# A change to a kernel

A Trainium2 kernel in Tile. Each change is traced through the code before it is run; then its result is given, and at the end why.

## The inputs

From the reference program:

~~~python
D_MODEL = 1024
BATCH = 1
SEQ = 1024
DEPTH = 1
HEAD_DIM = 64
D_MIX = D_MODEL
D_A = (3 * D_MIX) // 8
D_B = (D_MIX - D_A) // 2
D_C = D_MIX - D_A - D_B
H_A = D_A // HEAD_DIM
H_B = D_B // HEAD_DIM
H_C = D_C // HEAD_DIM
DECAY_LORA = 64
AAA_LORA = 64
N_SHIFT = 3 * D_A + DECAY_LORA + AAA_LORA
N_IN = N_SHIFT + 3 * D_B + 3 * D_C + H_C + D_MIX
BLOCK = 128
NORM_EPS = 1e-6
GN_EPS = 64e-5
kernel_name = "hybrid_rwkv7_stickbreak_fox"
_drawn_inputs = setup_inputs
def setup_inputs(seed: int = 0) -> dict:
    key = jax.random.key(seed)
    ks = jax.random.split(key, 17)
    nrm = jax.random.normal
    f32 = jnp.float32
    return {
        "x": nrm(ks[0], (BATCH, SEQ, D_MODEL), f32),
        "norm_w": 1.0 + 0.02 * nrm(ks[1], (DEPTH, D_MODEL), f32),
        "w_in": nrm(ks[2], (DEPTH, D_MODEL, N_IN), f32) * D_MODEL ** -0.5,
        "b_f": jax.random.uniform(ks[3], (DEPTH, H_C), f32, 1.0, 4.0),
        "mu": jax.random.uniform(ks[4], (DEPTH, N_SHIFT), f32),
        "w0": jax.random.uniform(ks[5], (DEPTH, D_A), f32, -6.0, 1.0),
        "w_up": 0.1 * nrm(ks[6], (DEPTH, DECAY_LORA, D_A), f32),
        "a0": 0.1 * nrm(ks[7], (DEPTH, D_A), f32),
        "a_up": 0.1 * nrm(ks[8], (DEPTH, AAA_LORA, D_A), f32),
        "k_k": 0.85 + 0.05 * nrm(ks[9], (DEPTH, D_A), f32),
        "k_a": 1.0 + 0.05 * nrm(ks[10], (DEPTH, D_A), f32),
        "r_k": 0.1 * nrm(ks[11], (DEPTH, H_A, HEAD_DIM), f32),
        "ln_x_w": 1.0 + 0.02 * nrm(ks[12], (DEPTH, D_A), f32),
        "ln_x_b": 0.02 * nrm(ks[13], (DEPTH, D_A), f32),
        "w_out": nrm(ks[14], (DEPTH, D_MIX, D_MODEL), f32) * D_MIX ** -0.5,
        "final_norm_w": 1.0 + 0.02 * nrm(ks[15], (D_MODEL,), f32),
    }
def setup_inputs(seed=0):
    import zlib
    import numpy as np
    out = dict(_drawn_inputs(seed))
    spreads = {}
    factors = {'norm_w': 3.166,
     'w_up': 4.334,
     'a0': 4.499,
     'k_k': 15.81,
     'k_a': 3.338,
     'ln_x_w': 51.194,
     'ln_x_b': 49.148,
     'final_norm_w': 8.168}
    for name, (base, spread) in spreads.items():
        noise = np.random.default_rng([zlib.crc32(name.encode()), seed]).standard_normal(out[name].shape)
        drawn = base * np.exp(spread * noise) if base else spread * noise
        out[name] = __import__('jax').numpy.asarray(drawn.astype(out[name].dtype))
    for name, factor in factors.items():
        out[name] = (out[name] * factor).astype(out[name].dtype)
    return out
~~~

## The kernel

This version passes the check below. Parts that the changes do not touch are left out, as marked.

~~~python
import math
from contextlib import ExitStack
import concourse.bass as bass
import concourse.tile as tile
from concourse import mybir
from concourse.masks import make_identity
from concourse._compat import with_exitstack
F32 = mybir.dt.float32
F32R = mybir.dt.float32r
BF16 = mybir.dt.bfloat16
I32 = mybir.dt.int32
AF = mybir.ActivationFunctionType
ALU = mybir.AluOpType
PSUM = bass.MemoryType.PSUM
DRAM = bass.MemoryType.DRAM
P = 128
S = 1024
D = 1024
KT = D // P
HD = 64
D_A, D_B, D_C = 384, 320, 320
NORM_EPS = 1e-6
GN_EPS = 64e-5
C = 64
NCH = S // C
# ... lines 26 to 29 left out
C_F, C_G = 3200, 3205
Y_TILES = [
    [(0, 128)], [(128, 128)], [(256, 128)],
    [(384, 128)], [(512, 128)], [(704, 128)], [(832, 128)],
    [(640, 64), (960, 64)],
]
# ... lines 36 to 42 stand in the diff
def pieces(cols):
    out = []
    for s, n in cols:
        if out and out[-1][0] + out[-1][1] == s:
            out[-1] = (out[-1][0], out[-1][1] + n)
        else:
            out.append((s, n))
    return out
def raw(ap):
    return ap.bitcast(F32)
@with_exitstack
def hybrid_trunk(ctx, tc, x, norm_w, w_in, b_f, mu, w0, w_up, a0, a_up, k_k, k_a,
                 r_k, ln_x_w, ln_x_b, w_out, final_norm_w, out, dbg=None):
    nc = tc.nc
    x2, out2 = x[0], out[0]
    dbg = dbg or {}
    cst = ctx.enter_context(tc.tile_pool(name="cst", bufs=1))
    hp = ctx.enter_context(tc.tile_pool(name="hp", bufs=1))
    wp = ctx.enter_context(tc.tile_pool(name="wp", bufs=2))
    yp = ctx.enter_context(tc.tile_pool(name="yp", bufs=1))
    stg = ctx.enter_context(tc.tile_pool(name="stg", bufs=2))
    dr = ctx.enter_context(tc.tile_pool(name="dr", bufs=1, space=DRAM))
    pj = ctx.enter_context(tc.tile_pool(name="pj", bufs=2, space=PSUM))
    ident = cst.tile([P, P], F32, name="ident")
    make_identity(nc, ident)
    identb = cst.tile([P, P], BF16, name="identb")
    nc.vector.tensor_copy(identb[:], ident[:])
    mtmp = cst.tile([P, P], F32, name="mtmp")
    amask = {}
    for kind, op_base in (("b", 0), ("c", 1)):
# ... lines 73 to 76 left out
        amask[kind] = cst.tile([P, P], BF16, name=f"amask_{kind}")
        nc.vector.tensor_copy(amask[kind][:], mtmp[:])
    gmask = cst.tile([P, 2 * C], F32, name="gmask")
    nc.gpsimd.memset(gmask[:], 1.0)
    for half in range(2):
        for inc in range(2):
# ... lines 83 to 89 stand in the diff
    blk = cst.tile([P, P], F32, name="blk")
    for t in (blk2, blk):
        nc.gpsimd.memset(t[:], 0.0)
# ... lines 93 to 98 stand in the diff
        nc.vector.tensor_scalar(t.bitcast(I32), v.bitcast(I32), 1, None, ALU.logical_shift_right)
        nc.vector.tensor_scalar(yv.bitcast(I32), t.bitcast(I32), -1.0, float(0x5F3759DF),
                                ALU.mult, ALU.add)
        for it in range(4):
            nc.vector.tensor_tensor(t, yv, yv, ALU.mult)
            nc.vector.scalar_tensor_tensor(t, t, -0.5, v, ALU.mult, ALU.mult)
            nc.vector.scalar_tensor_tensor(v if it == 3 else yv, t, 1.5, yv, ALU.add, ALU.mult)
# ... lines 106 to 108 left out
    at = 0
# ... lines 110 to 123 left out
    def col(name, j):
        return vec[:, vcol[name] + j:vcol[name] + j + 1]
    hh = [hp.tile([P, S], F32R, name=f"hh{k}") for k in range(KT)]
    hl = [hp.tile([P, S], F32R, name=f"hl{k}") for k in range(KT)]
    with tc.tile_pool(name="xs", bufs=4) as xsp, \
            tc.tile_pool(name="px", bufs=2, space=PSUM) as px:
# ... lines 130 to 132 left out
        for half in range(2):
            xn = []
            for i in range(4):
                tok = half * 4 + i
                xt = xsp.tile([P, D], F32, name="xt")
                nc.sync.dma_start(xt[:], x2[tok * P:(tok + 1) * P, :])
                junk = xsp.tile([P, D], F32, name="xjunk", bufs=1)
# ... lines 140 to 147 stand in the diff
                pt = px.tile([P, 512], F32, name="pt", tag="px")
                for i in range(4):
                    nc.tensor.transpose(pt[:, i * P:(i + 1) * P], xn[i][:, k * P:(k + 1) * P],
                                        ident[:])
                sl = slice(half * 512, half * 512 + 512)
                nc.scalar.activation(hh[k][:, sl], pt[:], AF.Copy, scale=col("norm_w", k))
                nc.vector.scalar_tensor_tensor(hl[k][:, sl], pt[:], col("norm_w", k),
                                               raw(hh[k][:, sl]), ALU.mult, ALU.subtract)
    om = cst.tile([P, 13], F32, name="om")
    nc.vector.tensor_scalar(om[:, 0:10], vec[:, vcol["mu"]:vcol["mu"] + 10], -1.0, 1.0,
                            ALU.mult, ALU.add)
    nc.vector.tensor_scalar(om[:, 10:13], vec[:, vcol["k_a"]:vcol["k_a"] + 3], -1.0, 1.0,
                            ALU.mult, ALU.add)
    wv = w_in[0].rearrange("(k p) n -> p k n", p=P)
    def load_w(src, cols):
        n = sum(c[1] for c in cols)
        wr = wp.tile([P, KT, P], F32, name="wr", tag="wr")
        at = 0
# ... lines 166 to 168 left out
        wh = wp.tile([P, KT, P], F32R, name="wh", tag="wh")
        wl = wp.tile([P, KT, P], F32R, name="wl", tag="wl")
# ... lines 171 to 173 left out
    def proj_t(cols, evac):
        n = sum(c[1] for c in cols)
        wh, wl = load_w(wv, cols)
        for half in range(2):
            sl = slice(half * 512, half * 512 + 512)
            ps = pj.tile([P, 512], F32, name="ps", tag="pj")
            for k in range(KT):
                nc.tensor.matmul(ps[:n, :], wh[:, k, :n], hh[k][:, sl], start=(k == 0), stop=False)
                nc.tensor.matmul(ps[:n, :], wh[:, k, :n], hl[k][:, sl], start=False, stop=False)
                nc.tensor.matmul(ps[:n, :], wl[:, k, :n], hh[k][:, sl], start=False,
                                 stop=(k == KT - 1))
            evac(half, ps)
# ... lines 186 to 189 left out
    cd = dr.tile([5, S], F32, name="cd")
    def split_evac(dst):
        def evac(half, ps):
            sl = slice(half * 512, half * 512 + 512)
            th = stg.tile([P, 512], F32R, name="th")
            tl = stg.tile([P, 512], F32R, name="tl")
            nc.scalar.copy(th[:], ps[:])
            nc.vector.tensor_tensor(tl[:], ps[:], raw(th[:]), ALU.subtract)
            for h in range(2):
                hs = slice(h * HD, (h + 1) * HD)
                nc.sync.dma_start(dst[h, 0, :, sl], raw(th[hs, :]))
                nc.sync.dma_start(dst[h, 1, :, sl], raw(tl[hs, :]))
        return evac
    def v_evac(dst):
        def evac(half, ps):
            tv = stg.tile([P, 512], F32, name="tv", bufs=1)
            nc.scalar.copy(tv[:], ps[:])
            pt = pj.tile([P, 512], F32, name="ptv", tag="pj")
            for i in range(4):
                nc.tensor.transpose(pt[:, i * P:(i + 1) * P], tv[:, i * P:(i + 1) * P], ident[:])
            tn = stg.tile([P, 512], F32, name="tn", bufs=1)
            nc.vector.tensor_copy(tn[:], pt[:])
            nc.sync.dma_start(dst[half * 512:half * 512 + 512].rearrange("(i p) c -> p i c", p=P),
                              tn[:].rearrange("p (i c) -> p i c", c=P))
        return evac
    cend = cst.tile([5, 1], F32, name="cend")
    def f_evac(half, ps):
        sl = slice(half * 512, half * 512 + 512)
# ... lines 218 to 224 left out
        nc.vector.tensor_tensor_scan(lf[:], lf[:], lt[:], 0.0 if half == 0 else cend[:],
                                     ALU.add, ALU.subtract)
        nc.vector.tensor_copy(cend[:], lf[:, 511:512])
        nc.vector.tensor_scalar_mul(lt[:], lf[:], -8.0)
        nc.sync.dma_start(cd[:, sl], lt[:])
    def qkv(m):
        cols = lambda w: [(head_cols(w, *hd), HD) for hd in ATT[m]]
# ... lines 232 to 239 stand in the diff
        pc = rctx.enter_context(tc.tile_pool(name="pc", bufs=2, space=PSUM))
        pm = rctx.enter_context(tc.tile_pool(name="pm", bufs=1, space=PSUM))
        def shifted(j, dst):
            m = col("mu", j)
            carry = rk.tile([P, 1], F32, name="carry", bufs=2)
            def evac(half, ps):
                o = half * 512
                nc.scalar.activation(dst[:, o:o + 512], ps[:], AF.Copy, scale=om[:, j:j + 1])
                nc.vector.scalar_tensor_tensor(dst[:, o + 1:o + 512], ps[:, 0:511], m,
                                               dst[:, o + 1:o + 512], ALU.mult, ALU.add)
                if half == 0:
                    nc.vector.tensor_scalar_mul(carry[:], ps[:, 511:512], m)
                else:
                    nc.vector.tensor_tensor(dst[:, o:o + 1], dst[:, o:o + 1], carry[:], ALU.add)
            proj_t([(j * P, P)], evac)
# ... lines 255 to 271 stand in the diff
            for half in range(2):
                sl = slice(half * 512, half * 512 + 512)
                ps = pm.tile([P, 512], F32, name="ps", tag="pm", bufs=1)
                nc.tensor.matmul(ps[:], wlora[0:64, p * P:(p + 1) * P], lo[0:64, sl],
                                 start=True, stop=True)
                nc.scalar.activation(L[:, half * 8:half * 8 + 8, 1:], c3(ps[:]), AF.Sigmoid,
                                     bias=col("w0", p))
                ps = pm.tile([P, 512], F32, name="ps", tag="pm", bufs=1)
# ... lines 280 to 289 stand in the diff
            nc.vector.tensor_tensor(fdec[:, 0:NCH - 1], fdec[:, 0:NCH - 1], L[:, 1:NCH, C // 2],
                                    ALU.add)
            Lm = rk.tile([P, NCH], F32, name="Lm")
            nc.vector.tensor_copy(Lm[:], L[:, :, C // 2])
            nc.vector.tensor_tensor(L[:], L[:], Lm[:].unsqueeze(2).to_broadcast([P, NCH, C + 1]),
                                    ALU.subtract)
            E1 = rk.tile([P, NCH, C + 1], F32, name="E1")
            nc.scalar.activation(E1[:], L[:], AF.Exp, scale=-QDEC)
# ... lines 298 to 351 stand in the diff
                ws = list(range(4 * g, min(4 * g + 4, NCH + 1)))
                ps = pm.tile([P, 512], F32, name="ps", tag="pm", bufs=1)
                for i, w in enumerate(ws):
                    nc.tensor.transpose(ps[:, i * P:(i + 1) * P], xv[:, w * C:w * C + P], ident[:])
                pv4 = ps[:].rearrange("p (w c) -> p w c", c=P)
                ev = [w for w in ws if w < NCH]
# ... lines 358 to 371 left out
            GA = rk.tile([P, NCH, 2, C], F32, name="GA")
            GR = rk.tile([P, NCH, 2, C], F32, name="GR")
            for g in range(NCH // 4):
                for h in range(2):
                    hs = slice(h * HD, (h + 1) * HD)
                    ps = pg.tile([P, 512], F32, name="ps", tag="pg")
# ... lines 378 to 384 left out
                    for i, G in enumerate((GA, GR)):
                        nc.vector.tensor_tensor(
                            G[:, 4 * g:4 * g + 4, h, :], p4[:, :, i, :],
                            gmask[:, i * C:(i + 1) * C].unsqueeze(1).to_broadcast([P, 4, C]),
                            ALU.mult)
            BKn = BK[:].rearrange("p c a t -> p c (a t)")
            for g in range(NCH // 4):
                ps = pm.tile([P, 512], F32, name="ps", tag="pm", bufs=1)
                for i in range(4):
# ... lines 394 to 410 stand in the diff
                n = H32 - 1 - s
                tmp = LT2[:, 0:s, 0:n]
                nc.vector.tensor_tensor(tmp, LT[:, 0:s, s:s + 1].to_broadcast([64, s, n]),
                                        LT[:, s:s + 1, s + 1:].to_broadcast([64, s, n]), ALU.mult)
                nc.vector.tensor_tensor(LT[:, 0:s, s + 1:], LT[:, 0:s, s + 1:], tmp, ALU.add)
# ... lines 416 to 430 stand in the diff
                    r0 = h * HD
                    nc.tensor.matmul(q1[r0 + H32:r0 + C, c, :], GA[r0:r0 + H32, c, h, H32:],
                                     T1[r0:r0 + H32, c, :], start=True, stop=True)
            for h in range(2):
                r0 = h * HD + H32
                nc.scalar.copy(T1[r0:r0 + H32], q1[r0:r0 + H32])
            q2 = pg.tile([P, NCH, H32], F32, name="q2", tag="pg")
            for c in range(NCH):
# ... lines 439 to 461 stand in the diff
                else:
                    px_ = pc.tile([P, C], F32, name="px_", tag="pc")
                    for h in range(2):
                        hs = slice(h * HD, (h + 1) * HD)
                        nc.tensor.matmul(px_[hs, :], AR[hs, c, 0, :], st[hs, :], start=True, stop=True)
                    Xt = rk.tile([P, C], F32, name="Xt", bufs=2)
                    nc.vector.tensor_tensor(Xt[:], px_[:], Z[:, c, :], ALU.add)
                    X = Xt[:]
# ... lines 470 to 476 stand in the diff
                    pst = pc.tile([P, C], F32, name="pst", tag="pc")
                    for h in range(2):
                        hs = slice(h * HD, (h + 1) * HD)
                        nc.tensor.matmul(pst[hs, :], BKn[:, c, hs], UV[:, c, h, :],
                                         start=True, stop=True)
                    sn = rk.tile([P, C], F32, name="sn", bufs=3)
# ... lines 483 to 489 left out
                for h in range(2):
                    hs = slice(h * HD, (h + 1) * HD)
                    if c > 0:
                        nc.tensor.matmul(yt[hs, c % 8, :], st[hs, :], AR[hs, c, 1, :],
                                         start=True, stop=False)
                    nc.tensor.matmul(yt[hs, c % 8, :], UV[:, c, h, :], GR[:, c, h, :],
                                     start=(c == 0), stop=True)
                if c < NCH - 1:
# ... lines 498 to 529 stand in the diff
            for z in range(2):
                zs = slice(z * HD, (z + 1) * HD)
                nc.sync.dma_start(raw(KS[zs]), kd[m][:, z].rearrange("h c t -> c h t"))
            for hl_ in range(2):
                for z in range(2):
                    zs = slice(z * HD, (z + 1) * HD)
                    nc.sync.dma_start(raw(QS[zs, :, hl_, :]), qd[m][:, hl_].rearrange("h c t -> c h t"))
            nc.sync.dma_start(VS[:], vd[m][:].rearrange("(j p) c -> p j c", p=P))
# ... lines 538 to 657 stand in the diff
def kernel(**inputs):
    import numpy as _np
    import concourse.bacc as _bacc
    import concourse.tile as _tile
# ... lines 662 to 665 left out
    for name in _INS:
        a = _np.ascontiguousarray(inputs[name])
        arrays[f"in_{name}_dram"] = a
        args.append(nc.dram_tensor(f"in_{name}_dram", a.shape, _mybir.dt.from_np(a.dtype),
                                   kind="ExternalInput").ap())
    for i, (shape, dtype) in enumerate(_OUTS):
        dt = _mybir.dt.from_np(_np.dtype(dtype))
        args.append(nc.dram_tensor(f"out_{i}_dram", shape, dt, kind="ExternalOutput").ap())
# ... lines 674 to 678 left out
~~~

## The check

Each version is built for the chip and then run in the instruction-level simulator with its race detector on. The run must end, and the outputs must be finite and agree with the reference within bounds. A version can fail by a data race, a semaphore race, a deadlock, NaN or inf, wrong values, a read of memory that it has not written, or a refusal by the build. The simulator fills memory that was never written with NaN and refuses most reads of bytes that still belong to an earlier tile. Tile gives a tile its slot at its first write; tiles of one tag take their slots in the order in which the code first writes them, while other ready work may be reordered; a deadlock over slots is found when the kernel is built.

## Change 1, to the kernel above

~~~diff
--- before.py
+++ after.py
@@ -36,7 +36,7 @@
 ATT = {3: (("b", 0), ("b", 1)), 4: (("b", 2), ("b", 3)),
        5: (("c", 0), ("c", 1)), 6: (("c", 2), ("c", 3)),
        7: (("b", 4), ("c", 4))}
-ATT_ORDER = [3, 5, 4, 6, 7]
+ATT_ORDER = [3, 4, 7, 5, 6]
 def head_cols(which, kind, h):
     base = {"q": (C_QB, C_QC), "k": (C_KB, C_KC), "v": (C_VB, C_VC)}[which]
     return (base[0] if kind == "b" else base[1]) + h * HD
@@ -83,7 +83,7 @@
             g = gmask[half * C:(half + 1) * C, inc * C:(inc + 1) * C]
             nc.gpsimd.affine_select(out=g, in_=g, compare_op=ALU.is_gt, fill=0.0,
                                     base=inc, pattern=[[1, C]], channel_multiplier=-1)
-    smask = cst.tile([P, NCH, C + 1], F32, name="smask")
+    smask = cst.tile([P, NCH // 2, C + 1], F32, name="smask")
     nc.gpsimd.memset(smask[:], 1.0)
     nc.gpsimd.memset(smask[:, :, 0:1], 0.0)
     blk2 = cst.tile([P, 2], F32, name="blk2")
@@ -93,6 +93,8 @@
     for h in range(2):
         nc.gpsimd.memset(blk2[h * HD:(h + 1) * HD, h:h + 1], 1.0)
         nc.gpsimd.memset(blk[h * HD:(h + 1) * HD, h * HD:(h + 1) * HD], 1.0)
+    epsc = cst.tile([P, 1], F32, name="epsc")
+    nc.gpsimd.memset(epsc[:], NORM_EPS)
     nsc = cst.tile([P, 3, 16], F32, name="nsc")
     def rsqrt(v, n, scr=None):
         yv, t = nsc[:, 0, :n], nsc[:, 1, :n]
@@ -140,8 +142,8 @@
                 ss = xsp.tile([P, 1], F32, name="xss")
                 nc.scalar.activation(junk[:], xt[:], AF.Square, accum_out=ss[:])
                 rs = xsp.tile([P, 1], F32, name="xrs")
-                nc.vector.tensor_scalar(rs[:], ss[:], 1.0 / D, NORM_EPS, ALU.mult, ALU.add)
-                rsqrt(rs[:], 1)
+                nc.scalar.activation(rs[:], ss[:], AF.Sqrt, bias=epsc[:], scale=1.0 / D)
+                nc.vector.reciprocal(rs[:], rs[:])
                 nc.vector.tensor_scalar_mul(xt[:], xt[:], rs[:])
                 xn.append(xt)
             for k in range(KT):
@@ -232,8 +234,19 @@
         proj_t(cols("q"), split_evac(qd[m]))
         proj_t(cols("k"), split_evac(kd[m]))
         proj_t(cols("v"), v_evac(vd[m]))
-    fillers = [lambda: qkv(ATT_ORDER[0]), lambda: proj_t([(C_F, 5)], f_evac)]
-    fillers += [lambda m=m: qkv(m) for m in ATT_ORDER[1:]]
+    def silu_evac(m):
+        def evac(half, ps):
+            sl = slice(half * 512, half * 512 + 512)
+            sg = stg.tile([P, 512], F32, name="sg", tag="tv", bufs=1)
+            nc.scalar.activation(sg[:], ps[:], AF.Sigmoid)
+            if m < 3:
+                nc.gpsimd.tensor_tensor(y[m][:, sl], y[m][:, sl], sg[:], ALU.mult)
+                nc.vector.tensor_tensor(y[m][:, sl], ps[:], y[m][:, sl], ALU.mult)
+            else:
+                nc.vector.tensor_tensor(y[m][:, sl], ps[:], sg[:], ALU.mult)
+        return evac
+    def gate(m):
+        proj_t([(C_G + s, n) for s, n in Y_TILES[m]], silu_evac(m))
     with ExitStack() as rctx:
         rk = rctx.enter_context(tc.tile_pool(name="rk", bufs=1))
         pg = rctx.enter_context(tc.tile_pool(name="pg", bufs=2, space=PSUM))
@@ -255,17 +268,42 @@
         lo = rk.tile([P, S], F32, name="lo")
         shifted(9, lo[:])
         nc.scalar.activation(lo[0:64, :], lo[0:64, :], AF.Tanh)
-        for p in range(3):
+        flat = lambda t: t[:].rearrange("p c t -> p (c t)")[:, 0:S]
+        c3 = lambda ap: ap.rearrange("p (c t) -> p c t", t=C)
+        def head_rsqrt(src, dst, op0, s0, op1, s1):
+            ps = pm.tile([P, 512], F32, name="ps", tag="pm", bufs=1)
+            for j in range(KT):
+                nc.tensor.matmul(ps[:, j:16:8], src[:, j * P:(j + 1) * P], blk2[:],
+                                 start=True, stop=True)
+            hv = rk.tile([P, 16], F32, name="hv", bufs=2)
+            nc.vector.tensor_scalar(hv[:], ps[:, 0:16], s0, s1, op0, op1)
+            rsqrt(hv[:], 16)
+            ps = pm.tile([P, 512], F32, name="ps", tag="pm", bufs=1)
+            nc.tensor.transpose(ps[0:16, 0:P], hv[:], ident[:])
+            ht = rk.tile([16, P], F32, name="ht", bufs=1)
+            nc.vector.tensor_copy(ht[:], ps[0:16, 0:P])
+            nc.sync.dma_start(dst[:], ht[:])
+        def head_bcast(dst, src):
+            for h in range(2):
+                nc.sync.dma_start(
+                    dst[h * HD:(h + 1) * HD],
+                    src[h * 8:h * 8 + 8].rearrange("j p -> (j p)").unsqueeze(0)
+                    .to_broadcast([HD, S]))
+        def rwkv_pair(p):
             big = lambda name, **kw: rk.tile([P, S], F32, name=name, **kw)
             xr, xk = big("xr"), big("xk")
             xv = rk.tile([P, C + S + C], F32, name="xv")
             nc.gpsimd.memset(xv[:, 0:C], 0.0)
             nc.gpsimd.memset(xv[:, C + S:], 0.0)
             v_ = xv[:, C:C + S]
-            shifted(p, xr[:])
             shifted(3 + p, xk[:])
-            shifted(6 + p, v_)
-            c3 = lambda ap: ap.rearrange("p (c t) -> p c t", t=C)
+            sq = big("sq")
+            nc.scalar.activation(sq[:], xk[:], AF.Square, scale=col("k_k", p))
+            n2d = dr.tile([16, P], F32, name=f"n2d{p}")
+            head_rsqrt(sq, n2d, ALU.max, 1e-24, ALU.mult, 1.0)
+            kn = inv = sq
+            head_bcast(inv[:], n2d)
+            nc.vector.scalar_tensor_tensor(kn[:], xk[:], col("k_k", p), inv[:], ALU.mult, ALU.mult)
             L = rk.tile([P, NCH, C + 1], F32, name="L")
             nc.gpsimd.memset(L[:, :, 0:1], 0.0)
             A = big("A")
@@ -280,10 +318,10 @@
                 nc.tensor.matmul(ps[:], wlora[64:128, p * P:(p + 1) * P], lo[64:128, sl],
                                  start=True, stop=True)
                 nc.scalar.activation(A[:, sl], ps[:], AF.Sigmoid, bias=col("a0", p))
-            flat = lambda t: t[:].rearrange("p c t -> p (c t)")[:, 0:S]
-            Lf = L[:].rearrange("p c t -> p (c t)")
-            nc.vector.tensor_tensor_scan(Lf, smask[:].rearrange("p c t -> p (c t)"), Lf, 0.0,
-                                         ALU.mult, ALU.add)
+            for half in range(2):
+                Lf = L[:, 8 * half:8 * half + 8].rearrange("p c t -> p (c t)")
+                nc.vector.tensor_tensor_scan(Lf, smask[:].rearrange("p c t -> p (c t)"), Lf, 0.0,
+                                             ALU.mult, ALU.add)
             fdec = rk.tile([P, NCH], F32, name="fdec", bufs=2)
             nc.vector.tensor_tensor(fdec[:, 0:NCH - 1], L[:, 0:NCH - 1, C], L[:, 0:NCH - 1, C // 2],
                                     ALU.subtract)
@@ -298,54 +336,34 @@
             nc.scalar.activation(L[:], L[:], AF.Exp, scale=QDEC)
             E2 = L
             nc.scalar.activation(fdec[:, 0:NCH - 1], fdec[:, 0:NCH - 1], AF.Exp, scale=-QDEC)
-            sq = big("sq")
-            nc.scalar.activation(sq[:], xk[:], AF.Square, scale=col("k_k", p))
-            n2d = dr.tile([16, P], F32, name=f"n2d{p}")
-            def head_rsqrt(src, dst, op0, s0, op1, s1):
-                ps = pm.tile([P, 512], F32, name="ps", tag="pm", bufs=1)
-                for j in range(KT):
-                    nc.tensor.matmul(ps[:, j:16:8], src[:, j * P:(j + 1) * P], blk2[:],
-                                     start=True, stop=True)
-                hv = rk.tile([P, 16], F32, name="hv", bufs=2)
-                nc.vector.tensor_scalar(hv[:], ps[:, 0:16], s0, s1, op0, op1)
-                rsqrt(hv[:], 16)
-                ps = pm.tile([P, 512], F32, name="ps", tag="pm", bufs=1)
-                nc.tensor.transpose(ps[0:16, 0:P], hv[:], ident[:])
-                ht = rk.tile([16, P], F32, name="ht", bufs=2)
-                nc.vector.tensor_copy(ht[:], ps[0:16, 0:P])
-                nc.sync.dma_start(dst[:], ht[:])
-            def head_bcast(dst, src):
-                for h in range(2):
-                    nc.sync.dma_start(
-                        dst[h * HD:(h + 1) * HD],
-                        src[h * 8:h * 8 + 8].rearrange("j p -> (j p)").unsqueeze(0)
-                        .to_broadcast([HD, S]))
-            head_rsqrt(sq, n2d, ALU.max, 1e-24, ALU.mult, 1.0)
-            inv = sq
-            head_bcast(inv[:], n2d)
+            shifted(p, xr[:])
+            shifted(6 + p, v_)
+            k2 = xk
+            ka = A
+            t2 = big("t2")
+            nc.vector.tensor_scalar(t2[:], A[:], col("k_a", p), om[:, 10 + p:11 + p],
+                                    ALU.mult, ALU.add)
+            nc.vector.tensor_tensor(ka[:], kn[:], A[:], ALU.mult)
+            nc.vector.tensor_tensor(k2[:], xk[:], t2[:], ALU.mult)
+            rkk = t2
+            nc.gpsimd.tensor_tensor(rkk[:], k2[:], xr[:], ALU.mult)
             AR = rk.tile([P, NCH, 2, C], F32, name="AR")
             BK = rk.tile([P, NCH, 2, C], F32, name="BK")
             kn = sq
-            nc.vector.scalar_tensor_tensor(kn[:], xk[:], col("k_k", p), inv[:], ALU.mult, ALU.mult)
             nc.vector.scalar_tensor_tensor(AR[:, :, 0, :], c3(kn[:]), -1.0, E1[:, :, 0:C],
                                            ALU.mult, ALU.mult)
             nc.vector.tensor_tensor(AR[:, :, 1, :], c3(xr[:]), E1[:, :, 1:], ALU.mult)
-            nc.vector.tensor_tensor(kn[:], kn[:], A[:], ALU.mult)
-            nc.vector.tensor_scalar(A[:], A[:], col("k_a", p), om[:, 10 + p:11 + p],
-                                    ALU.mult, ALU.add)
-            nc.vector.tensor_tensor(xk[:], xk[:], A[:], ALU.mult)
             for h in range(2):
                 hs = slice(h * HD, (h + 1) * HD)
-                nc.vector.tensor_tensor(BK[hs, :, h, :], c3(kn[:])[hs], E2[hs, :, 1:], ALU.mult)
-                nc.vector.tensor_tensor(BK[hs, :, 1 - h, :], c3(xk[:])[hs], E2[hs, :, 1:], ALU.mult)
-            nc.gpsimd.tensor_tensor(xk[:], xk[:], xr[:], ALU.mult)
+                nc.vector.tensor_tensor(BK[hs, :, h, :], c3(ka[:])[hs], E2[hs, :, 1:], ALU.mult)
+                nc.vector.tensor_tensor(BK[hs, :, 1 - h, :], c3(k2[:])[hs], E2[hs, :, 1:], ALU.mult)
             rkb = rk.tile([P, P], F32, name="rkb")
             nc.vector.tensor_scalar_mul(rkb[:], blk[:], col("r_k", p))
             BV = y[p]
             for half in range(2):
                 sl = slice(half * 512, half * 512 + 512)
                 ps = pm.tile([P, 512], F32, name="ps", tag="pm", bufs=1)
-                nc.tensor.matmul(ps[:], rkb[:], xk[:, sl], start=True, stop=True)
+                nc.tensor.matmul(ps[:], rkb[:], rkk[:, sl], start=True, stop=True)
                 nc.vector.tensor_tensor(BV[:, sl], ps[:], v_[:, sl], ALU.mult)
             UV = rk.tile([P, NCH, 2, C], F32, name="UV")
             for g in range(5):
@@ -394,17 +412,29 @@
                     nc.tensor.transpose(ps[:, i * P:(i + 1) * P],
                                         BK[:, 4 * g + i].rearrange("p a t -> p (a t)"), ident[:])
                 nc.scalar.copy(BKn[:, 4 * g:4 * g + 4, :].rearrange("p c k -> p (c k)"), ps[:])
+            Z = rk.tile([P, NCH, C], F32, name="Z")
+            for g in range(2):
+                ps = pg.tile([P, 8, C], F32, name="ps", tag="pg")
+                for i in range(8):
+                    c = 8 * g + i
+                    for h in range(2):
+                        ks = slice(64, 128) if h == 0 else slice(0, 64)
+                        nc.tensor.matmul(ps[h * HD:(h + 1) * HD, i, :], GA[ks, c, h, :],
+                                         UV[ks, c, h, :], start=True, stop=True)
+                nc.scalar.copy(Z[:, 8 * g:8 * g + 8, :], ps[:])
             H32 = C // 2
             dTi = dr.tile([2, 2, NCH, H32, H32], F32, name=f"dTi{p}")
             dTo = dr.tile([2, 2, NCH, H32, H32], F32, name=f"dTo{p}")
             dTt = dr.tile([2, NCH, H32, H32], F32, name=f"dTt{p}")
-            sq32 = lambda t: flat(t)[0:64].rearrange("p (j t) -> p j t", t=H32)
-            LT, LT2 = sq32(E1), sq32(L)
-            for b in range(2):
-                for h in range(2):
-                    r0 = h * HD + b * H32
-                    nc.sync.dma_start(dTi[b, h].rearrange("c j t -> j c t"),
-                                      GA[r0:r0 + H32, :, h, b * H32:(b + 1) * H32])
+            LT = flat(E1)[0:64].rearrange("p (j t) -> p j t", t=H32)
+            LT2 = flat(L)[0:64].rearrange("p (j t) -> p j t", t=H32)
+            for g in range(2):
+                gs = slice(8 * g, 8 * g + 8)
+                for b in range(2):
+                    for h in range(2):
+                        r0 = h * HD + b * H32
+                        nc.sync.dma_start(dTi[b, h, gs].rearrange("c j t -> j c t"),
+                                          GA[r0:r0 + H32, gs, h, b * H32:(b + 1) * H32])
             nc.sync.dma_start(LT, dTi[:].rearrange("b h c j t -> (b h c) j t"))
             nc.vector.memset(flat(E1)[0:64, 0:H32 * H32:H32 + 1], 1.0)
             for s in range(1, H32 - 1):
@@ -416,15 +446,13 @@
             nc.sync.dma_start(dTo[:].rearrange("b h c j t -> (b h c) j t"), LT)
             nc.scalar.copy(LT2[0:32].rearrange("p t j -> p j t"), LT[0:32])
             nc.sync.dma_start(dTt[:].rearrange("h c t j -> (h c) t j"), LT2[0:32])
-            R = sq[:].rearrange("p (c t) -> p c t", t=C)
-            nc.gpsimd.memset(sq[:], 0.0)
             T1 = A[:, 0:NCH * H32].rearrange("p (c t) -> p c t", t=H32)
             for h in range(2):
-                for b in range(2):
+                nc.sync.dma_start(T1[h * HD:h * HD + H32], dTt[h].rearrange("c t j -> t c j"))
+                for b in (1, 0):
                     r0 = h * HD + b * H32
-                    nc.sync.dma_start(R[r0:r0 + H32, :, b * H32:(b + 1) * H32],
+                    nc.sync.dma_start(GA[r0:r0 + H32, :, h, b * H32:(b + 1) * H32],
                                       dTo[b, h].rearrange("c j t -> j c t"))
-                nc.sync.dma_start(T1[h * HD:h * HD + H32], dTt[h].rearrange("c t j -> t c j"))
             q1 = pg.tile([P, NCH, H32], F32, name="q1", tag="pg")
             for c in range(NCH):
                 for h in range(2):
@@ -439,23 +467,14 @@
                 for h in range(2):
                     r0 = h * HD
                     nc.tensor.matmul(q2[r0:r0 + H32, c, :], T1[r0 + H32:r0 + C, c, :],
-                                     R[r0 + H32:r0 + C, c, H32:], start=True, stop=True)
+                                     GA[r0 + H32:r0 + C, c, h, H32:], start=True, stop=True)
             for h in range(2):
                 r0 = h * HD
-                nc.scalar.copy(R[r0:r0 + H32, :, H32:], q2[r0:r0 + H32])
-            Z = c3(flat(L))
-            for g in range(2):
-                ps = pg.tile([P, 8, C], F32, name="ps", tag="pg")
-                for i in range(8):
-                    c = 8 * g + i
-                    for h in range(2):
-                        ks = slice(64, 128) if h == 0 else slice(0, 64)
-                        nc.tensor.matmul(ps[h * HD:(h + 1) * HD, i, :], GA[ks, c, h, :],
-                                         UV[ks, c, h, :], start=True, stop=True)
-                nc.scalar.copy(Z[:, 8 * g:8 * g + 8, :], ps[:])
+                nc.scalar.copy(GA[r0:r0 + H32, :, h, H32:], q2[r0:r0 + H32])
             st = None
             yt = None
-            Y = GA[:].rearrange("p c h t -> p (c h t)")[:, 0:S]
+            Y = big("Y")[:]
+            Y2 = Z[:].rearrange("p c t -> p (c t)")
             for c in range(NCH):
                 if c == 0:
                     X = Z[:, 0, :]
@@ -470,7 +489,7 @@
                 pu = pc.tile([P, C], F32, name="pu", tag="pc")
                 for h in range(2):
                     hs = slice(h * HD, (h + 1) * HD)
-                    nc.tensor.matmul(pu[hs, :], R[hs, c, :], X[hs], start=True, stop=True)
+                    nc.tensor.matmul(pu[hs, :], GA[hs, c, h, :], X[hs], start=True, stop=True)
                 nc.vector.tensor_copy(UV[0:64, c, 0, :], pu[0:64, :])
                 nc.scalar.copy(UV[64:128, c, 1, :], pu[64:128, :])
                 if c < NCH - 1:
@@ -498,32 +517,36 @@
                     st = sn
                     if c < NCH - 2:
                         fst = rk.tile([P, C], F32, name="fst", bufs=2)
-                        nc.gpsimd.tensor_scalar_mul(fst[:], sn[:], fdec[:, c + 1:c + 2])
+                        nc.vector.tensor_scalar_mul(fst[:], sn[:], fdec[:, c + 1:c + 2])
                 if c % 8 == 7:
                     sl = slice((c - 7) * C, (c + 1) * C)
                     yf = yt[:].rearrange("p c t -> p (c t)")
                     nc.scalar.copy(Y[:, sl], yf)
-                    nc.scalar.activation(A[:, sl], yf, AF.Square)
+                    nc.scalar.activation(Y2[:, sl], yf, AF.Square)
             gvd = dr.tile([16, P], F32, name=f"gvd{p}")
-            head_rsqrt(A, gvd, ALU.mult, 1.0 / HD, ALU.add, GN_EPS)
-            GI = flat(E1)
+            head_rsqrt(Y2, gvd, ALU.mult, 1.0 / HD, ALU.add, GN_EPS)
+            GI = UV[:].rearrange("p c h t -> p (c h t)")[:, 0:S]
             head_bcast(GI, gvd)
             nc.vector.scalar_tensor_tensor(Y, Y, col("ln_w", p), GI, ALU.mult, ALU.mult)
             nc.vector.scalar_tensor_tensor(y[p][:], Y, col("ln_b", p), BV[:], ALU.add, ALU.add)
-            for _ in range(2):
-                fillers.pop(0)()
+        rwkv_pair(0)
+        qkv(ATT_ORDER[0])
+        rwkv_pair(1)
+        qkv(ATT_ORDER[1])
+        gate(0)
+        rwkv_pair(2)
+        qkv(ATT_ORDER[2])
+        gate(1)
+        proj_t([(C_F, 5)], f_evac)
+    yp2 = ctx.enter_context(tc.tile_pool(name="yp2", bufs=1))
+    y += [yp2.tile([P, S], F32, name=f"y{m}") for m in range(3, 8)]
     with ExitStack() as actx:
-        yp2 = actx.enter_context(tc.tile_pool(name="yp2", bufs=1))
         ap_ = actx.enter_context(tc.tile_pool(name="att", bufs=1))
         pz = actx.enter_context(tc.tile_pool(name="pz", bufs=3, space=PSUM))
         pt_ = actx.enter_context(tc.tile_pool(name="ptr", bufs=2, space=PSUM))
         pv = actx.enter_context(tc.tile_pool(name="pv", bufs=1, space=PSUM))
-        y += [yp2.tile([P, S], F32, name=f"y{m}") for m in range(3, 8)]
-        G_ = [ap_.tile([P, S + 1], F32, name=f"G{i}") for i in range(2)]
-        for g in G_:
-            nc.vector.memset(g[:, S:S + 1], 1.0)
-        turn = 0
-        for m in ATT_ORDER:
+        turn = [0]
+        def load_tile(m):
             QS = ap_.tile([P, 2, 2, S], F32R, name="QS")
             KS = ap_.tile([P, 2, S], F32R, name="KS")
             VS = ap_.tile([P, KT, P], F32, name="VS", bufs=2)
@@ -538,120 +561,154 @@
             cb = {}
             for h, (kind, n) in enumerate(ATT[m]):
                 if kind == "c":
-                    cb[h] = ap_.tile([P, S], F32, name="cb", bufs=2)
-                    nc.sync.dma_start(cb[h][:], cd[n:n + 1, :].to_broadcast([P, S]))
+                    cb[h] = ap_.tile([P, S + 1], F32, name="cb", tag="G", bufs=2)
+                    nc.sync.dma_start(cb[h][:, 0:S], cd[n:n + 1, :].to_broadcast([P, S]))
+            return QS, KS, VS, cb
+        def weights(m, h, i, ld):
+            QS, KS, VS, cb = ld
+            kind, n = ATT[m][h]
+            nk = (i + 1) * P
+            wide = [(s, min(512, nk - s)) for s in range(0, nk, 512)]
+            zt = []
+            qs = slice(i * P, (i + 1) * P)
+            for s, w in wide:
+                z = pz.tile([P, 512], F32, name="z", tag="z")
+                last = s + w == nk
+                nc.tensor.matmul(z[:, :w], QS[:, h, 0, qs], KS[:, h, s:s + w],
+                                 start=True, stop=False)
+                nc.tensor.matmul(z[:, :w], QS[:, h, 1, qs], KS[:, h, s:s + w],
+                                 start=False, stop=not last)
+                if last:
+                    nc.tensor.matmul(z[:, w - P:w], identb[:], amask[kind][:],
+                                     start=False, stop=True)
+                zt.append(z)
+            W = ap_.tile([P, S], F32, name="W", bufs=3)
+            if kind == "b":
+                g = ap_.tile([P, S + 1], F32, name="g", tag="G", bufs=2)
+                o = S - nk
+                nc.gpsimd.memset(g[:, S:S + 1], 1.0)
+                for (s, w), z in zip(wide, zt):
+                    nc.scalar.activation(g[:, o + s:o + s + w], z[:, :w], AF.Sigmoid, scale=-0.125)
+                    nc.scalar.activation(W[:, s:s + w], z[:, :w], AF.Sigmoid, scale=0.125)
+                gr = g[:, o:S][:, ::-1]
+                nc.vector.tensor_tensor_scan(gr, gr, gr, 1.0, ALU.mult, ALU.bypass)
+                nc.vector.tensor_tensor(W[:, :nk], W[:, :nk], g[:, o + 1:S + 1], ALU.mult)
+            else:
+                mx = ap_.tile([P, 2], F32, name="mx", bufs=4)
+                for a, ((s, w), z) in enumerate(zip(wide, zt)):
+                    nc.vector.tensor_tensor_reduce(W[:, s:s + w], z[:, :w], cb[h][:, s:s + w],
+                                                   0.125, -3.0e38, ALU.add, ALU.max,
+                                                   mx[:, a:a + 1])
+                nm = ap_.tile([P, 1], F32, name="nm", bufs=4)
+                if len(wide) == 2:
+                    nc.vector.tensor_scalar(nm[:], mx[:, 0:1], mx[:, 1:2], -1.0, ALU.max, ALU.mult)
+                else:
+                    nc.vector.tensor_scalar_mul(nm[:], mx[:, 0:1], -1.0)
+                sm = ap_.tile([P, 1], F32, name="sm", bufs=4)
+                nc.scalar.activation(W[:, :nk], W[:, :nk], AF.Exp, bias=nm[:], accum_out=sm[:])
+                nc.vector.reciprocal(sm[:], sm[:])
+                nc.vector.tensor_scalar_mul(W[:, :nk], W[:, :nk], sm[:])
+            AT = ap_.tile([P, S], F32, name="AT", bufs=2)
+            for s, w in wide:
+                pt = pt_.tile([P, 512], F32, name="pt", tag="pt")
+                for j in range(w // P):
+                    nc.tensor.transpose(pt[:, j * P:(j + 1) * P],
+                                        W[:, s + j * P:s + (j + 1) * P], ident[:])
+                if kind == "c" or turn[0] % 4 == 3:
+                    nc.scalar.copy(AT[:, s:s + w], pt[:, :w])
+                else:
+                    nc.scalar.copy(AT[:, s:s + w], pt[:, :w])
+                turn[0] += 1
+            return AT
+        def attend(m, heads, ld):
+            VS = ld[2]
+            ys = slice(heads[0] * HD, (heads[-1] + 1) * HD)
             for i in range(8):
-                nk = (i + 1) * P
                 if i % 4 == 0:
                     av = pv.tile([P, 512], F32, name="av")
-                for h, (kind, n) in enumerate(ATT[m]):
-                    wide = [(s, min(512, nk - s)) for s in range(0, nk, 512)]
-                    zt = []
-                    qs = slice(i * P, (i + 1) * P)
-                    for s, w in wide:
-                        z = pz.tile([P, 512], F32, name="z", tag="z")
-                        last = s + w == nk
-                        nc.tensor.matmul(z[:, :w], QS[:, h, 0, qs], KS[:, h, s:s + w],
-                                         start=True, stop=False)
-                        nc.tensor.matmul(z[:, :w], QS[:, h, 1, qs], KS[:, h, s:s + w],
-                                         start=False, stop=not last)
-                        if last:
-                            nc.tensor.matmul(z[:, w - P:w], identb[:], amask[kind][:],
-                                             start=False, stop=True)
-                        zt.append(z)
-                    W = ap_.tile([P, S], F32, name="W", bufs=2)
-                    if kind == "b":
-                        g = G_[turn % 2]
-                        turn += 1
-                        o = S - nk
-                        for (s, w), z in zip(wide, zt):
-                            nc.scalar.activation(g[:, o + s:o + s + w], z[:, :w], AF.Sigmoid, scale=-0.125)
-                            nc.scalar.activation(W[:, s:s + w], z[:, :w], AF.Sigmoid, scale=0.125)
-                        gr = g[:, o:S][:, ::-1]
-                        nc.vector.tensor_tensor_scan(gr, gr, gr, 1.0, ALU.mult, ALU.bypass)
-                        nc.vector.tensor_tensor(W[:, :nk], W[:, :nk], g[:, o + 1:S + 1], ALU.mult)
-                    else:
-                        mx = ap_.tile([P, 2], F32, name="mx", bufs=4)
-                        for a, ((s, w), z) in enumerate(zip(wide, zt)):
-                            nc.vector.tensor_tensor_reduce(W[:, s:s + w], z[:, :w], cb[h][:, s:s + w],
-                                                           0.125, -3.0e38, ALU.add, ALU.max,
-                                                           mx[:, a:a + 1])
-                        nm = ap_.tile([P, 1], F32, name="nm", bufs=4)
-                        if len(wide) == 2:
-                            nc.vector.tensor_scalar(nm[:], mx[:, 0:1], mx[:, 1:2], -1.0, ALU.max, ALU.mult)
-                        else:
-                            nc.vector.tensor_scalar_mul(nm[:], mx[:, 0:1], -1.0)
-                        sm = ap_.tile([P, 1], F32, name="sm", bufs=4)
-                        nc.scalar.activation(W[:, :nk], W[:, :nk], AF.Exp, bias=nm[:], accum_out=sm[:])
-                        nc.vector.reciprocal(sm[:], sm[:])
-                        nc.gpsimd.tensor_scalar_mul(W[:, :nk], W[:, :nk], sm[:])
-                    AT = ap_.tile([P, S], F32, name="AT", bufs=2)
-                    for s, w in wide:
-                        pt = pt_.tile([P, 512], F32, name="pt", tag="pt")
-                        for j in range(w // P):
-                            nc.tensor.transpose(pt[:, j * P:(j + 1) * P],
-                                                W[:, s + j * P:s + (j + 1) * P], ident[:])
-                        if h == 0:
-                            nc.scalar.copy(AT[:, s:s + w], pt[:, :w])
-                        else:
-                            nc.vector.tensor_copy(AT[:, s:s + w], pt[:, :w])
-                    hs = slice(h * HD, (h + 1) * HD)
-                    for j in range(i + 1):
+                ats = [weights(m, h, i, ld) for h in heads]
+                for j in range(i + 1):
+                    for h, AT in zip(heads, ats):
+                        hs = slice(h * HD, (h + 1) * HD)
                         nc.tensor.matmul(av[hs, (i % 4) * P:(i % 4 + 1) * P], VS[:, j, hs],
                                          AT[:, j * P:(j + 1) * P], start=(j == 0), stop=(j == i))
                 if i % 4 == 3:
                     sl = slice((i - 3) * P, (i + 1) * P)
-                    nc.vector.tensor_copy(y[m][:, sl], av[:])
-    for m in range(8):
-        def g_evac(half, ps, m=m):
-            sl = slice(half * 512, half * 512 + 512)
-            sg = stg.tile([P, 512], F32, name="sg", tag="tv", bufs=1)
-            nc.scalar.activation(sg[:], ps[:], AF.Sigmoid)
-            nc.gpsimd.tensor_tensor(y[m][:, sl], y[m][:, sl], sg[:], ALU.mult)
-            nc.vector.tensor_tensor(y[m][:, sl], ps[:], y[m][:, sl], ALU.mult)
-        proj_t([(C_G + s, n) for s, n in Y_TILES[m]], g_evac)
-    yh, yl = hh, hl
-    for m in range(8):
-        nc.scalar.copy(yh[m][:], y[m][:])
-        nc.vector.tensor_tensor(yl[m][:], y[m][:], raw(yh[m][:]), ALU.subtract)
+                    nc.vector.tensor_tensor(y[m][ys, sl], av[ys], y[m][ys, sl], ALU.mult)
+        gate(3)
+        ld = load_tile(3)
+        attend(3, [0, 1], ld)
+        gate(4)
+        ld = load_tile(4)
+        attend(4, [0, 1], ld)
+        gate(7)
+        gate(5)
+        gate(6)
+        gate(2)
+        ld = load_tile(7)
+        attend(7, [0], ld)
+        qkv(5)
+        attend(7, [1], ld)
+        ld = load_tile(5)
+        attend(5, [0, 1], ld)
+        qkv(6)
+        ld = load_tile(6)
+        attend(6, [0, 1], ld)
     with ExitStack() as octx:
-        op = octx.enter_context(tc.tile_pool(name="op", bufs=2))
+        op = octx.enter_context(tc.tile_pool(name="op", bufs=1))
         po = octx.enter_context(tc.tile_pool(name="po", bufs=3, space=PSUM))
         NQ = 256
-        res = op.tile([P, 8, D], F32, name="res", bufs=1)
         fn = op.tile([P, D], F32, name="fn", bufs=1)
-        nc.sync.dma_start(fn[:], final_norm_w.unsqueeze(0).to_broadcast([P, D]))
+        nc.scalar.dma_start(fn[:], final_norm_w.unsqueeze(0).to_broadcast([P, D]))
+        yh = [op.tile([P, S], F32R, name=f"yh{m}") for m in range(8)]
+        yl = [op.tile([P, S], F32R, name=f"yl{m}") for m in range(8)]
+        for m in range(8):
+            nc.scalar.copy(yh[m][:], y[m][:])
+            nc.vector.tensor_tensor(yl[m][:], y[m][:], raw(yh[m][:]), ALU.subtract)
+        wq = []
+        for q in range(D // NQ):
+            if q == 0:
+                tiles = [op.tile([P, S], F32R, name=f"o{i}") for i in range(4)]
+            else:
+                tiles = [(hh if i < 2 else hl)[2 * q + i % 2] for i in range(4)]
+            for part in range(2):
+                wr = wp.tile([P, 4, NQ], F32, name="wro", tag="wr")
+                for mm in range(4):
+                    at = 0
+                    for s, n in Y_TILES[4 * part + mm]:
+                        nc.sync.dma_start(wr[at:at + n, mm, :], w_out[0][s:s + n, q * NQ:(q + 1) * NQ])
+                        at += n
+                fw = wr[:].rearrange("p m n -> p (m n)")
+                nc.scalar.copy(tiles[part][:], fw)
+                nc.gpsimd.tensor_tensor(tiles[2 + part][:], fw, raw(tiles[part][:]), ALU.subtract)
+            wq.append(tiles)
+        ss = op.tile([P, 8, 4], F32, name="ss")
+        rs = op.tile([P, 8], F32, name="rs")
+        res = [op.tile([P, D], F32, name="res", bufs=8) for i in range(8)] if False else y
         for i in range(8):
-            nc.sync.dma_start(res[:, i, :], x2[i * P:(i + 1) * P, :])
+            nc.scalar.dma_start(res[i][:], x2[i * P:(i + 1) * P, :])
         for q in range(D // NQ):
-            wr = op.tile([P, 8, NQ], F32, name="or", bufs=1)
-            for m in range(8):
-                at = 0
-                for s, n in Y_TILES[m]:
-                    nc.sync.dma_start(wr[at:at + n, m, :], w_out[0][s:s + n, q * NQ:(q + 1) * NQ])
-                    at += n
-            wh = op.tile([P, 8, NQ], F32R, name="oh")
-            wl = op.tile([P, 8, NQ], F32R, name="ol")
-            nc.scalar.copy(wh[:], wr[:])
-            nc.gpsimd.tensor_tensor(wl[:], wr[:], raw(wh[:]), ALU.subtract)
+            tiles = wq[q]
             for i in range(8):
                 ts_ = slice(i * P, (i + 1) * P)
                 ps = po.tile([P, NQ], F32, name="ps")
                 for m in range(8):
-                    nc.tensor.matmul(ps[:], yh[m][:, ts_], wh[:, m, :], start=(m == 0), stop=False)
-                    nc.tensor.matmul(ps[:], yh[m][:, ts_], wl[:, m, :], start=False, stop=False)
-                    nc.tensor.matmul(ps[:], yl[m][:, ts_], wh[:, m, :], start=False, stop=(m == 7))
+                    ms = slice((m % 4) * NQ, (m % 4 + 1) * NQ)
+                    wh, wl = tiles[m // 4], tiles[2 + m // 4]
+                    nc.tensor.matmul(ps[:], yh[m][:, ts_], wh[:, ms], start=(m == 0), stop=False)
+                    nc.tensor.matmul(ps[:], yh[m][:, ts_], wl[:, ms], start=False, stop=False)
+                    nc.tensor.matmul(ps[:], yl[m][:, ts_], wh[:, ms], start=False, stop=(m == 7))
                 qs = slice(q * NQ, (q + 1) * NQ)
-                nc.vector.tensor_tensor(res[:, i, qs], ps[:], res[:, i, qs], ALU.add)
-        for i in range(8):
-            junk = op.tile([P, D], BF16, name="ojunk", bufs=1)
-            ss = op.tile([P, 1], F32, name="oss")
-            nc.scalar.activation(junk[:], res[:, i, :], AF.Square, accum_out=ss[:])
-            rs = op.tile([P, 1], F32, name="ors")
-            nc.vector.tensor_scalar(rs[:], ss[:], 1.0 / D, NORM_EPS, ALU.mult, ALU.add)
-            rsqrt(rs[:], 1)
-            nc.vector.scalar_tensor_tensor(res[:, i, :], res[:, i, :], rs[:], fn[:], ALU.mult, ALU.mult)
-            nc.sync.dma_start(out2[i * P:(i + 1) * P, :], res[:, i, :])
+                nc.vector.tensor_tensor(res[i][:, qs], ps[:], res[i][:, qs], ALU.add)
+                junk = op.tile([P, NQ], BF16, name="ojunk", bufs=2)
+                nc.scalar.activation(junk[:], res[i][:, qs], AF.Square, accum_out=ss[:, i, q:q + 1])
+                if q == 3:
+                    r1 = rs[:, i:i + 1]
+                    nc.vector.tensor_reduce(r1, ss[:, i, :], axis=mybir.AxisListType.X, op=ALU.add)
+                    nc.scalar.activation(r1, r1, AF.Sqrt, bias=epsc[:], scale=1.0 / D)
+                    nc.vector.reciprocal(r1, r1)
+                    nc.vector.scalar_tensor_tensor(res[i][:], res[i][:], r1, fn[:], ALU.mult, ALU.mult)
+                    nc.sync.dma_start(out2[i * P:(i + 1) * P, :], res[i][:])
 _INS = ["x", "norm_w", "w_in", "b_f", "mu", "w0", "w_up", "a0", "a_up", "k_k", "k_a", "r_k",
         "ln_x_w", "ln_x_b", "w_out", "final_norm_w"]
 _OUTS = [((1, 1024, 1024), "float32")]
~~~

### Trace

1. Hunks in order.
   - `ATT_ORDER` is permuted.
   - `smask` shrinks to `[P, 8, 65]`.
   - `epsc` is new, and row norms use `AF.Sqrt` plus `reciprocal`.
   - `silu_evac`/`gate` replace the late gate loop and take `sg` from tag `tv`.
   - `rwkv_pair` replaces the pair loop: `sq`/`kn` move up, `t2` is new, `ht` drops to one buffer, and the scan runs in halves.
   - `Z` becomes its own tile and its matmuls move up. `R` becomes blocks of `GA`. `Y` is a new tile, `Y2` lies in `Z`, and `GI` lies in `UV`.
   - `yp2` moves from `actx` to `ctx`.
   - Attention becomes `load_tile`/`weights`/`attend`, with tag `G` shared by `g` and `cb`, and `W` at 3 buffers.
   - The output part gets `yh`, `yl` and `o0..o3` in `op`. Weights for q = 1..3 go in `hh`/`hl`, residuals go in `y`, and `wr` comes from `wp`.

2. Scan halves. `Lf` covers 8 × 65 = 520 columns and `smask` has 520. Column 0 of every 65 holds 0.0, so the state resets there and the initial 0.0 is harmless for half 1. This gives the same values as one scan.

3. `sq`, `inv` and `kn` share bytes. `head_rsqrt` matmuls read `sq`, the result goes through `n2d`, then `head_bcast` writes `sq`, and `scalar_tensor_tensor(kn..., inv...)` overwrites it elementwise. Tile orders each pair by its tracked accesses. `t2` reads `A` before `ka = A` is overwritten, and `k2` reads `xk` and `t2` before `rkk` overwrites `t2`. The algebra matches the old code.

4. Does `GA` hold the zero block that `R` got from its memset? The mask keeps `inc + t - p > 0`. For `inc` 0, rows 32..63 with columns 0..31 are all zero, and no later write touches that block. `dTo` fills [0:32, 0:32] and [32:64, 32:64]. `q1` reads the old upper-right block as lhsT before `nc.scalar.copy(GA[r0:r0 + H32, :, h, H32:], q2...)` replaces it. `Z` reads the other 64 partitions of each head, and does so before `UV` receives `pu`. The aliasing is sound.

5. Is `Y2` in `Z` written too early? At c = 7 it writes columns 0..511, which are `Z` chunks 0..7, all added into `Xt` by then. At c = 15 it writes chunks 8..15, also used. `GI` takes `UV` chunks 0..7 after the loop. These places are clean.

6. Attention slots. In tile 7, `cb` for head 1 holds one of the two `G` slots and `g` cycles through the other, so progress continues. Tile 5's two `cb` first writes come after tile 7's last use, and tile 6's come after tile 5's. `attend` holds two `AT` tiles with two slots. PSUM is pj 2 + pz 3 + ptr 2 + pv 1 = 8 banks. `attend(7, [0], ld)` uses `av[ys]` on 0..63 only, which were written. `gate(m)` writes `y[m]` for m ≥ 3 before the multiply, and `f_evac` writes `cd` before `load_tile(7)`.

7. SBUF in the recurrent phase, bytes per partition.
   - `hp` 16 × 4096 = 65536; `wp` 3 × 2 × 4096 = 24576; `yp` 3 × 4096 = 12288.
   - `stg`: `th` and `tl` 8192, `tv` and `tn` 4096, so 12288 printed. `lf` and `lt` are in left-out lines; call their extra X.
   - `cst`: about 5440, with `vec` estimated at 192.
   - `rk`: `lo` 4096, `wlora` about 1536 (left out), `xr`/`xk` 8192, `xv` 4608, `L` and `E1` 8320, `A`/`sq`/`t2`/`Z`/`Y` 20480, `AR`/`BK`/`UV`/`GA`/`GR` 40960, small tiles 3200; together 91392.
   - Total 211520 + X. The Trainium skill's SBUF page gives 224 KiB less 16 KiB of descriptor scratch, about 208 KiB = 212992. About 1472 remain. This fits if X is zero or small, but it cannot be settled from printed lines.

8. SBUF in attention: base 65536 + 24576 + 12288 + 12288 + 5440 = 120128, `yp2` 20480, and `att` = QS 16384 + KS 8192 + VS 8192 + G 8256 + W 12288 + AT 8192 + small 384 = 61888. Total 202496 + X, so the margin is about 10 KiB.

9. SBUF in the output phase. `op` opens while `cst`, `hp`, `wp`, `yp`, `stg` and now `yp2` are all open.
   - `fn` 4096.
   - `yh = [op.tile([P, S], F32R, name=f"yh{m}") for m in range(8)]`: 32768. `yl`: 32768.
   - `o0..o3`: 16384. `ss`, `rs` and `ojunk`: 1184.
   - `op` is 87200. Total 120128 + 20480 + 87200 = 227808 + X, over 212992 by 14816.

10. Can any part be shared? `yh`/`yl` cannot be `hh`/`hl`, since the latter hold weights for q = 1..3 (`tiles = [(hh if i < 2 else hl)[2 * q + i % 2] ...]`). The 16 names must be distinct, as all are read in every q. `y` stays live as `res`. Large tiles alone are hh/hl 16 + yh/yl 16 + y 8 + o 4 + fn 1 = 45 × 4096 = 184320. With `wp`, written again as `wro`, that is 208896. The printed `stg` of 12288 makes 221184, already past 212992 without `cst`. Even dropping the whole of `stg` from the 227808 leaves 215520.

11. Old output phase for comparison: `yp2` closed with `actx`, `yh, yl = hh, hl` cost nothing, and `op` was about 79872 on a base near 122208, that is 202080 + X. The old attention phase came to about 208672 + X, so the count is consistent with the passing code and with a 208 KiB limit. The new code adds 64 KiB of `yh`/`yl` and 20 KiB of `yp2` while dropping `res`, `or`, `oh` and `ol`.

12. Remaining output code. `wro` is 4 × 256 × 4 = 4096 and matches the `wr` slot. `ss[:, i, q]` is filled for all four q before `tensor_reduce`. `if False else y` selects `y`, whose old contents are read by the `yh`/`yl` copies before the residual DMA. No value fault appears here.

13. Weighing: the recurrence rewrite and attention slots hold up. The output pool needs about 222.5 KiB with all open pools against about 208 KiB usable, on any schedule, and is met at the build. The forecast is a refusal for lack of SBUF space. The doubt is only whether the builder's usable limit is larger than stated or whether it overlaps open pools.

Verdict before the run: the build refuses it (chance of passing: 17 in 100).

### Result

The version was refused by the build.

~~~text
ValueError: Not enough space for pool "op" with 85.15625 kb per partition, max_allocated=0 in MemoryType.SB. There was 68.53125 kb per partition left
  Pool allocated at kernel.py:658
  line 732, in kernel: hybrid_trunk(tc, *args)
~~~

## Trying a fix

Steps 9 and 10 found it. The `op` tiles of step 9 make 87200 bytes, the message's 85.15625 kb; 68.53125 kb is 70176 bytes, so 17024 are missing. The idle `wh`/`wl` slots can hold `o0..o3` (16384), and an idle `th` slot each `ojunk` (1024 together).

~~~diff
--- before.py
+++ after.py
@@ -669,5 +669,6 @@
         for q in range(D // NQ):
             if q == 0:
-                tiles = [op.tile([P, S], F32R, name=f"o{i}") for i in range(4)]
+                tiles = [wp.tile([P, S], F32R, name=f"o{i}", tag="wh" if i < 2 else "wl")
+                         for i in range(4)]
             else:
                 tiles = [(hh if i < 2 else hl)[2 * q + i % 2] for i in range(4)]
@@ -701,5 +702,5 @@
                 qs = slice(q * NQ, (q + 1) * NQ)
                 nc.vector.tensor_tensor(res[i][:, qs], ps[:], res[i][:, qs], ALU.add)
-                junk = op.tile([P, NQ], BF16, name="ojunk", bufs=2)
+                junk = stg.tile([P, NQ], BF16, name="ojunk", tag="th")
                 nc.scalar.activation(junk[:], res[i][:, qs], AF.Square, accum_out=ss[:, i, q:q + 1])
                 if q == 3:
~~~

`op` falls to 69792 bytes, 384 under the space left, and neither `wp` nor `stg` grows, since the borrowed tiles are no larger than their slots. `load_w` and `split_evac` have no call after `qkv(6)`, so two `wh`, two `wl` and two `th` slots come free without a cycle of waits. The size is nearly certain; the risk is a fault in the rewritten recurrence or attention that the refusal hid. Chance of passing: 77 in 100.

The patched version passed the check.

The run confirms that `op` fits at 69792 bytes with 384 to spare, and that nothing hidden behind the refusal fails the check; the patched version was not run on a chip. The patch cures the fault: `o0` to `o3` and `ojunk` take slots that other pools already held. It gives up no part of the change. `hh[0]`, `hh[1]`, `hl[0]` and `hl[1]` still lie idle, a place to gain more room. Neither hunk was tested alone.

## Why change 1 failed

The deciding rule comes from the message: a pool must fit in the space that the pools still open leave. The earlier kernel was protected in two ways. `yh, yl = hh, hl` took no new space, and `yp2` closed with `actx` before `op` opened. The change removed both, by making sixteen new tiles and by taking `yp2` from `ctx`. `res = y` adds nothing to `op`.

On a chip. The build refuses this version, so no program exists and nothing reaches a chip.

The trace in hindsight. Steps 9 and 10 decided it.

Step 5's "all added into `Xt` by then" is wrong for chunk 0: at c = 0 the code sets `X = Z[:, 0, :]`, and the `pu` matmuls read it directly. That read also comes before the write at c = 7, so the step's conclusion stands.

Step 9's "over 212992 by 14816" is 2208 too low, and the printed lines do not show what makes up the difference. Step 13's "about 222.5 KiB" is low as well. Step 8's "margin is about 10 KiB" is likewise high: 70176 − 61888 = 8288.

Step 7's "together 91392" is too large for `rk`. Before `yp2`, the message implies 70176 + 20480 = 90656 free, and `rk` was accepted there. The 1536 for `wlora` was a guess from left-out lines; without it the sum is 89856, which fits.

Step 11's base "near 122208" recounts to 120128 + 2080 − 32 = 122176, and its `op` "about 79872" to 80000, so its sums 202080 and 208672 become 202176 and 208640.

Step 10's "`yh`/`yl` cannot be `hh`/`hl`" is too strong. The weights for q = 1..3 take only indices 2 to 7, so `hh[0]`, `hh[1]`, `hl[0]` and `hl[1]` could hold four of the sixteen tiles. The step also passed over the `wh` and `wl` slots of `wp`, idle after the last projection, where the patched version keeps `o0` to `o3`.

Steps 7 to 11 rested on left-out `vec`, `lf` and `lt`. The result settles that the recurrence and attention pools fit.

To carry over. When a change keeps a pool open longer and replaces aliases of old tiles with new ones, add up the new pool in bytes and compare it with what all pools still open leave. Check which old tiles and slots, such as `hh[0]` or the `wh` slots of `wp`, the new use leaves idle.
